# Layer-0 start-up: normalised-activation hi/lo split shared between the scalar and vector engines, with first weight split and load order rearranged

A Trainium2 kernel in raw Bass, reviewed for correctness before it was run.

## The reference

~~~python
import jax, jax.numpy as jnp
from jax import lax
import numpy as np
D_MODEL = 1024
BATCH = 1
SEQ = 256
DEPTH = 2
N_BRANCH = 4
MIX_W = 256
SGU_GROUPS = 4
SGU_CHUNK = 128
N_Q_HEADS = 4
N_KV_HEADS = 2
HEAD_DIM = 64
WINDOW = 128
ROT_DIM = HEAD_DIM // 4
ROPE_THETA = 500000.0
SHORT_CONV = 3
CONFORMER_CONV = 31
N_GROUPS = 4
EXPERTS_PER_GROUP = 4
N_EXPERTS = N_GROUPS * EXPERTS_PER_GROUP
TOP_K = 2
D_EXPERT = 256
EPS = 1e-6
IN_WIDTHS = (MIX_W, MIX_W,
             N_Q_HEADS * HEAD_DIM, N_KV_HEADS * HEAD_DIM, N_KV_HEADS * HEAD_DIM,
             MIX_W, MIX_W, MIX_W,
             MIX_W, MIX_W)
D_IN = sum(IN_WIDTHS)
kernel_name = 'hybrid_gated_branches_hier_moe'
def rmsnorm(x, g):
    xf = x.astype(jnp.float32)
    y = xf * lax.rsqrt(jnp.mean(xf * xf, axis=-1, keepdims=True) + EPS)
    return (y * g.astype(jnp.float32)).astype(x.dtype)
def layernorm(x, g, b):
    xf = x.astype(jnp.float32)
    mu = jnp.mean(xf, axis=-1, keepdims=True)
    xc = xf - mu
    var = jnp.mean(xc * xc, axis=-1, keepdims=True)
    y = xc * lax.rsqrt(var + EPS) * g.astype(jnp.float32) + b.astype(jnp.float32)
    return y.astype(x.dtype)
def causal_dwconv(x, w):
    k, c = w.shape
    return lax.conv_general_dilated(x, w[:, None, :], window_strides=(1,), padding=[(k - 1, 0)],
                                    dimension_numbers=('NWC', 'WIO', 'NWC'), feature_group_count=c)
def split_cols(p):
    outs, start = [], 0
    for w in IN_WIDTHS:
        outs.append(p[..., start:start + w])
        start += w
    return outs
def rope_tables(positions):
    inv = ROPE_THETA ** (-jnp.arange(0, ROT_DIM, 2, dtype=jnp.float32) / ROT_DIM)
    ang = positions.astype(jnp.float32)[..., None] * inv
    return jnp.cos(ang)[:, :, None, :], jnp.sin(ang)[:, :, None, :]
def apply_partial_rope(x, cos, sin):
    half = ROT_DIM // 2
    x1 = x[..., :half].astype(jnp.float32)
    x2 = x[..., half:ROT_DIM].astype(jnp.float32)
    rot = jnp.concatenate([x1 * cos - x2 * sin, x2 * cos + x1 * sin], axis=-1).astype(x.dtype)
    return jnp.concatenate([rot, x[..., ROT_DIM:]], axis=-1)
def sgu_mixer(u, v, ln_g, ln_b, w_s, b_s):
    bsz, s, _ = u.shape
    nc = s // SGU_CHUNK
    u = jax.nn.gelu(u)
    v = layernorm(jax.nn.gelu(v), ln_g, ln_b)
    vc = v.reshape(bsz, nc, SGU_CHUNK, SGU_GROUPS, MIX_W // SGU_GROUPS)
    causal = jnp.tril(jnp.ones((SGU_CHUNK, SGU_CHUNK), dtype=bool))
    w = jnp.where(causal[None], w_s, 0)
    z = jnp.einsum('gts,bnsgc->bntgc', w, vc) + b_s.T[None, None, :, :, None]
    return u * z.reshape(bsz, s, MIX_W)
def swa_sink_attention(q, k, v, qn_g, kn_g, sinks, cos, sin):
    bsz, s, _ = q.shape
    nb = s // WINDOW
    grp = N_Q_HEADS // N_KV_HEADS
    q = apply_partial_rope(rmsnorm(q.reshape(bsz, s, N_Q_HEADS, HEAD_DIM), qn_g), cos, sin)
    k = apply_partial_rope(rmsnorm(k.reshape(bsz, s, N_KV_HEADS, HEAD_DIM), kn_g), cos, sin)
    v = v.reshape(bsz, s, N_KV_HEADS, HEAD_DIM)
    qb = q.reshape(bsz, nb, WINDOW, N_KV_HEADS, grp, HEAD_DIM)
    def band(t):
        tb = t.reshape(bsz, nb, WINDOW, N_KV_HEADS, HEAD_DIM)
        prev = jnp.pad(tb, ((0, 0), (1, 0), (0, 0), (0, 0), (0, 0)))[:, :-1]
        return jnp.concatenate([prev, tb], axis=2)
    kb, vb = band(k), band(v)
    sc = jnp.einsum('bnqhgd,bnkhd->bnhgqk', qb, kb, preferred_element_type=jnp.float32) * (HEAD_DIM ** -0.5)
    qi = jnp.arange(WINDOW)[:, None]
    ki = jnp.arange(2 * WINDOW)[None, :]
    diff = qi + WINDOW - ki
    in_win = (diff >= 0) & (diff < WINDOW)
    first = (jnp.arange(nb) == 0)[:, None, None]
    valid = in_win[None] & ~(first & (ki < WINDOW)[None])
    sc = jnp.where(valid[None, :, None, None], sc, -jnp.inf)
    sink = sinks.astype(jnp.float32).reshape(N_KV_HEADS, grp)[None, None, :, :, None, None]
    m = jnp.maximum(jnp.max(sc, axis=-1, keepdims=True), sink)
    p = jnp.exp(sc - m)
    p = p / (jnp.sum(p, axis=-1, keepdims=True) + jnp.exp(sink - m))
    o = jnp.einsum('bnhgqk,bnkhd->bnqhgd', p.astype(vb.dtype), vb)
    return o.reshape(bsz, s, N_Q_HEADS * HEAD_DIM)
def short_conv_mixer(b_gate, c_gate, xin, w3):
    return c_gate * causal_dwconv(b_gate * xin, w3)
def conformer_conv(a, gate, w31, b31, cn_g, cn_b):
    y = a * jax.nn.sigmoid(gate)
    y = causal_dwconv(y, w31) + b31
    return jax.nn.silu(layernorm(y, cn_g, cn_b))
def mixing_block(h, cos, sin, w_in, sgu_ln_g, sgu_ln_b, sgu_w, sgu_b, q_norm_g, k_norm_g, sinks,
                 conv3_w, conv31_w, conv31_b, cnorm_g, cnorm_b, w_branch, w_gate, b_gate, w_o):
    bsz, s, _ = h.shape
    a_u, a_v, b_q, b_k, b_v, c_b, c_c, c_x, d_a, d_g = split_cols(h @ w_in)
    y_a = sgu_mixer(a_u, a_v, sgu_ln_g, sgu_ln_b, sgu_w, sgu_b)
    y_b = swa_sink_attention(b_q, b_k, b_v, q_norm_g, k_norm_g, sinks, cos, sin)
    y_c = short_conv_mixer(c_b, c_c, c_x, conv3_w)
    y_d = conformer_conv(d_a, d_g, conv31_w, conv31_b, cnorm_g, cnorm_b)
    ys = jnp.stack([y_a, y_b, y_c, y_d], axis=2)
    gates = jax.nn.sigmoid(h @ w_gate + b_gate).reshape(bsz, s, N_BRANCH, D_MODEL)
    merged = jnp.einsum('bsnc,ncd,bsnd->bsd', ys, w_branch, gates)
    return merged @ w_o
def hier_moe(h, w_group, b_group, w_expert, b_expert, w_e_gate, w_e_up, w_e_down):
    bsz, s, d = h.shape
    t = h.reshape(-1, d)
    g_logits = (t @ w_group + b_group).astype(jnp.float32)
    g_idx = jnp.argmax(g_logits, axis=-1)
    g_w = jnp.take_along_axis(jax.nn.softmax(g_logits, axis=-1), g_idx[:, None], axis=-1)
    e_logits = (t @ w_expert + b_expert).astype(jnp.float32).reshape(-1, N_GROUPS, EXPERTS_PER_GROUP)
    e_in = jnp.take_along_axis(e_logits, g_idx[:, None, None], axis=1)[:, 0]
    top_v, top_i = lax.top_k(e_in, TOP_K)
    top_w = jax.nn.softmax(top_v, axis=-1) * g_w
    expert_id = g_idx[:, None] * EXPERTS_PER_GROUP + top_i
    combine = jnp.sum(jax.nn.one_hot(expert_id, N_EXPERTS, dtype=jnp.float32) * top_w[..., None], axis=1)
    hid = jax.nn.silu(jnp.einsum('td,edf->tef', t, w_e_gate)) * jnp.einsum('td,edf->tef', t, w_e_up)
    out = jnp.einsum('tef,efd,te->td', hid, w_e_down, combine.astype(t.dtype))
    return out.reshape(bsz, s, d)
def setup_inputs(seed: int = 0) -> dict:
    key = jax.random.key(seed)
    ks = jax.random.split(key, 32)
    L = DEPTH
    f32 = jnp.float32
    def nrm(k, shape, scale):
        return jax.random.normal(k, shape, dtype=f32) * scale
    def gain(k, shape):
        return 1.0 + nrm(k, shape, 0.02)
    return {
        'x': nrm(ks[0], (BATCH, SEQ, D_MODEL), 1.0),
        'positions': jnp.broadcast_to(jnp.arange(SEQ, dtype=jnp.int32)[None], (BATCH, SEQ)),
        'norm1_g': gain(ks[1], (L, D_MODEL)),
        'w_in': nrm(ks[2], (L, D_MODEL, D_IN), D_MODEL ** -0.5),
        'sgu_ln_g': gain(ks[3], (L, MIX_W)),
        'sgu_ln_b': nrm(ks[4], (L, MIX_W), 0.02),
        'sgu_w': nrm(ks[5], (L, SGU_GROUPS, SGU_CHUNK, SGU_CHUNK), SGU_CHUNK ** -0.5),
        'sgu_b': gain(ks[6], (L, SGU_GROUPS, SGU_CHUNK)),
        'q_norm_g': gain(ks[7], (L, HEAD_DIM)),
        'k_norm_g': gain(ks[8], (L, HEAD_DIM)),
        'sinks': nrm(ks[9], (L, N_Q_HEADS), 0.5),
        'conv3_w': nrm(ks[10], (L, SHORT_CONV, MIX_W), SHORT_CONV ** -0.5),
        'conv31_w': nrm(ks[11], (L, CONFORMER_CONV, MIX_W), CONFORMER_CONV ** -0.5),
        'conv31_b': nrm(ks[12], (L, MIX_W), 0.02),
        'cnorm_g': gain(ks[13], (L, MIX_W)),
        'cnorm_b': nrm(ks[14], (L, MIX_W), 0.02),
        'w_branch': nrm(ks[15], (L, N_BRANCH, MIX_W, D_MODEL), MIX_W ** -0.5),
        'w_gate': nrm(ks[16], (L, D_MODEL, N_BRANCH * D_MODEL), D_MODEL ** -0.5),
        'b_gate': nrm(ks[17], (L, N_BRANCH * D_MODEL), 0.02),
        'w_o': nrm(ks[18], (L, D_MODEL, D_MODEL), D_MODEL ** -0.5),
        'norm2_g': gain(ks[19], (L, D_MODEL)),
        'w_group': nrm(ks[20], (L, D_MODEL, N_GROUPS), D_MODEL ** -0.5),
        'b_group': nrm(ks[21], (L, N_GROUPS), 0.01),
        'w_expert': nrm(ks[22], (L, D_MODEL, N_EXPERTS), D_MODEL ** -0.5),
        'b_expert': nrm(ks[23], (L, N_EXPERTS), 0.01),
        'w_e_gate': nrm(ks[24], (L, N_EXPERTS, D_MODEL, D_EXPERT), D_MODEL ** -0.5),
        'w_e_up': nrm(ks[25], (L, N_EXPERTS, D_MODEL, D_EXPERT), D_MODEL ** -0.5),
        'w_e_down': nrm(ks[26], (L, N_EXPERTS, D_EXPERT, D_MODEL), D_EXPERT ** -0.5),
    }
def reference(x, positions, norm1_g, w_in, sgu_ln_g, sgu_ln_b, sgu_w, sgu_b, q_norm_g, k_norm_g, sinks,
              conv3_w, conv31_w, conv31_b, cnorm_g, cnorm_b, w_branch, w_gate, b_gate, w_o,
              norm2_g, w_group, b_group, w_expert, b_expert, w_e_gate, w_e_up, w_e_down):
    cos, sin = rope_tables(positions)
    for l in range(DEPTH):
        h = rmsnorm(x, norm1_g[l])
        x = x + mixing_block(h, cos, sin, w_in[l], sgu_ln_g[l], sgu_ln_b[l], sgu_w[l], sgu_b[l],
                             q_norm_g[l], k_norm_g[l], sinks[l], conv3_w[l], conv31_w[l], conv31_b[l],
                             cnorm_g[l], cnorm_b[l], w_branch[l], w_gate[l], b_gate[l], w_o[l])
        h = rmsnorm(x, norm2_g[l])
        x = x + hier_moe(h, w_group[l], b_group[l], w_expert[l], b_expert[l],
                         w_e_gate[l], w_e_up[l], w_e_down[l])
    return x
_drawn_inputs = setup_inputs
def setup_inputs(seed=0):
    import zlib
    import numpy as np
    out = dict(_drawn_inputs(seed))
    spreads = {}
    factors = {'sgu_ln_g': 20.708,
     'sgu_ln_b': 13.836,
     'q_norm_g': 4.017,
     'k_norm_g': 6.623,
     'sinks': 69.518,
     'cnorm_g': 12.097,
     'cnorm_b': 12.986,
     'b_gate': 3.25,
     'b_group': 90.123,
     'b_expert': 20.924,
     'sgu_b': 5.951,
     'norm2_g': 3.518}
    for name, (base, spread) in spreads.items():
        noise = np.random.default_rng([zlib.crc32(name.encode()), seed]).standard_normal(out[name].shape)
        drawn = base * np.exp(spread * noise) if base else spread * noise
        out[name] = __import__('jax').numpy.asarray(drawn.astype(out[name].dtype))
    for name, factor in factors.items():
        out[name] = (out[name] * factor).astype(out[name].dtype)
    return out
~~~

## The kernel before

This version passed the check below.

Parts that the change does not touch are left out, as marked.

~~~python
from contextlib import ExitStack
import numpy as np
import concourse.bass as bass
from concourse import mybir
F32 = mybir.dt.float32
F32R = mybir.dt.float32r
I32 = mybir.dt.int32
ALU = mybir.AluOpType
ACT = mybir.ActivationFunctionType
AX = mybir.AxisListType.X
P = 128
EPS = 1e-6
ROPE_THETA = 500000.0
NEG = -1.0e30
RAW = 4
RAW_M = 6
PART = 4
UNIT = 2048
DMAS = 2
def trunk(nc, x_in, positions, norm1_g, w_in, sgu_ln_g, sgu_ln_b, sgu_w, sgu_b, q_norm_g, k_norm_g, sinks,
          conv3_w, conv31_w, conv31_b, cnorm_g, cnorm_b, w_branch, w_gate, b_gate, w_o,
          norm2_g, w_group, b_group, w_expert, b_expert, w_e_gate, w_e_up, w_e_down, out):
    DEPTH, D, D_IN = w_in.shape
    SEQ = x_in.shape[1]
    T = SEQ // P
    KT = D // P
    NBR, MIX = w_branch.shape[1], w_branch.shape[2]
    CT = MIX // P
    GS = sgu_w.shape[1]
    HD = q_norm_g.shape[1]
    NQ = sinks.shape[1]
    NKV = (D_IN - 7 * MIX - NQ * HD) // (2 * HD)
    NH = NQ + NKV
    ROT = HD // 4
    HALF = ROT // 2
    K3, K31 = conv3_w.shape[1], conv31_w.shape[1]
    NG = w_group.shape[2]
    NE = w_expert.shape[2]
    EPG = NE // NG
    F = w_e_gate.shape[3]
    FT = F // P
    NR = NG + NE
    assert (T, KT, CT, GS, NQ, NG, EPG, FT) == (2, 8, 2, 4, 4, 4, 4, 2) and SEQ == 256
    units_a = [("in", b, h) for b in range(4) for h in range(2)] + [("in_last", 4, h) for h in range(2)]
    GB = [0, 2, 4, 6, 1, 3, 5, 7]
# ... lines 46 to 52 left out
    PART_H = (0, 1, 2, 3, 1, 2)
    NA, NM = len(units_a), len(units_m)
    SKIP = NM - len(units_h)
    assert all(n % r == 0 for n, r in ((NA, RAW), (NA, PART), (NM, RAW_M), (NM, PART)))
    G0, O0 = 10, 32
    GQ = [n for n, u in enumerate(units_a) if u[0] == "gate_q"]
    YU = [n for n, u in enumerate(units_a) if u[0] == "branch"]
    AHEAD = PART - 1
# ... lines 61 to 86 left out
    with ExitStack() as ctx:
        def sb(name, shape, dt=F32):
            return ctx.enter_context(nc.sbuf_tensor(name, shape, dt))
        def raw_at(slot):
            return raw[:, slot, :] if slot < RAW else mid[:, (slot - RAW) * UNIT:(slot - RAW + 1) * UNIT]
        def sem(name):
            return ctx.enter_context(nc.semaphore(name))
# ... lines 94 to 123 left out
        NROW = K31 + 3 + K3
        rows = sb("rows", [NROW, MIX])
        BR = NBR * KT
# ... lines 127 to 181 left out
        tab = sb("tab", [P, 3, 10], I32)
        h_hi = a_hi[:, :].rearrange("p (k s) -> p k s", k=KT)
        h_lo = a_lo[:, :].rearrange("p (k s) -> p k s", k=KT)
        g_hi = y_lo[:, 2:4, :].rearrange("p a s -> p (a s)").rearrange("p (k s) -> p k s", k=KT)
# ... lines 186 to 217 left out
        Y_BANKS = ((4, 5), (6, 7), (4, 5), (6, 7), (1, 2), (3, 0), (4, 5), (6, 7))
        Y_AFTER = {2: 0, 3: 1, 6: 2, 7: 3}
        O_BANKS = ((1, 2), (3, 0))
        X_BANKS = ((6, 7), (4, 5))
        GT_BANKS = (6, 7, 2, 3, 0, 4, 5, 1)
        small_bank, cw_bank = 1, 2
        LG, RANK, COUNT, POSB = (0, 32), (64, 72), 80, 256
        bank = [ctx.enter_context(nc.psum_tensor(f"bank{i}", [P, 512], F32)) for i in range(8)]
# ... lines 226 to 228 left out
        unit_used = sem("unit_used")
        x_loaded, pos_loaded = [sem(f"x_loaded{t}") for t in range(T)], sem("pos_loaded")
        par_g = sem("par_g")
        par_a, par_r = sem("par_a"), sem("par_r")
        pool_consts = sem("pool_consts")
# ... lines 234 to 240 left out
        MAXP = NG + 3
        DVE_STEPS = 165
# ... lines 243 to 260 left out
        def _(sp):
            for t in range(T):
                sp.dma_start(x[:, t, :], x_in[0, P * t:P * t + P, :]).then_inc(x_loaded[t], 16)
            def norm_gains(l):
                sp.dma_start(g1[:, :], norm1_g[l].rearrange("(p c) -> p c", c=KT)).then_inc(par_g, 16)
            def mixer_parameters(l):
                sp.dma_start(lng[:, :], row(sgu_ln_g, l)).then_inc(par_a, 16)
# ... lines 268 to 288 left out
            def load_half(at, l, e0):
                for n, (kind, i, h) in enumerate(units_h):
# ... lines 291 to 293 left out
                    for j in range(2):
                        for q in range(2):
# ... lines 296 to 303 left out
                            sp.dma_start(d, s).then_inc(landed[slot], 16)
            def load(at, n, kind, i, h, l, e=None, first=False):
                slot = at.raw(n)
                if first and RAW <= n < RAW_M:
                    sp.wait_ge(S("y_lo_done"), 4 * (l + 1))
                else:
# ... lines 310 to 319 left out
                                                                       512 * i:512 * i + 256]
                    elif kind == "gate":
                        d = dst.rearrange("p (c m) -> p c m", c=4)[:, 2 * j:2 * j + 2, :]
                        s = w_gate[l].rearrange("(p c) m -> p c m", c=KT)[:, 4 * h + 2 * j:4 * h + 2 * j + 2,
                                                                         512 * i:512 * i + 512]
                    elif kind == "gate_q":
                        d = dst[:, 512 * j:512 * j + 512]
                        s = w_gate[l].rearrange("(p c) m -> p c m", c=KT)[:, 2 * h + j, 512 * i:512 * i + 512]
                    elif kind == "branch":
                        d = dst.rearrange("p (r m) -> p r m", m=256)[:, 4 * j:4 * j + 4, :]
                        s = w_branch[l].rearrange("n (c p) m -> p (n c) m", p=P)[:, 4 * j:4 * j + 4, 256 * i:256 * i + 256]
                    elif kind == "out":
                        d = dst[:, 1024 * j:1024 * j + 1024]
                        s = w_o[l, P * (i + j):P * (i + j + 1), :]
                    elif kind == "gu":
                        d = dst[:, 1024 * j:1024 * j + 1024].rearrange("p (c f) -> p c f", c=4)
                        w = (w_e_gate, w_e_up)[j]
                        s = w[l, e].rearrange("(p c) f -> p c f", c=KT)[:, 4 * h:4 * h + 4, :]
                    else:
                        d = dst[:, 1024 * j:1024 * j + 1024]
                        s = w_e_down[l, e, P * j:P * j + P, :]
                    sp.dma_start(d, s).then_inc(landed[slot], 16)
            def first_units(at, l, n0=0):
                for n in range(n0, AHEAD):
                    load(at, n, *units_a[n], l)
            load(At(0, 0, False), 0, *units_a[0], 0)
            norm_gains(0)
            first_units(At(0, 0, False), 0, 1)
            load(At(0, 0, False), AHEAD, *units_a[AHEAD], 0)
            sp.dma_start(posi[:, :], positions[0].rearrange("(t p) -> p t", p=P),
                         allow_slow_non_contiguous=True).then_inc(pos_loaded, 16)
            mixer_parameters(0)
            router_parameters(0)
            sp.wait_ge(S("tab_zero"), 1)
            for l in range(DEPTH):
                before = sp.value_load(tab[0:1, 0, 9:10], min_val=0, max_val=DEPTH * MAXP) if l else 0
                at = At(l, before, False)
                for n in range(AHEAD if l else AHEAD + 1, NA):
                    load(at, n, *units_a[n], l)
                at = At(l, before, True)
                for n, (kind, i, h) in enumerate(units_m):
                    load(at, n, kind, i, h, l, i, first=True)
                with sp.Fori(1, NG - 1) as g:
                    at = At(l, before + g, True)
                    for n, (kind, i, h) in enumerate(units_m):
                        load(at, n, kind, i, h, l, g * EPG + i)
                sp.wait_ge(S("tab_ready"), l + 1)
                lastp = sp.value_load(tab[0:1, 0, 7:8], min_val=NG, max_val=MAXP - 1)
                with sp.Fori(NG - 1, lastp) as p:
                    e0 = sp.value_load(tab[0:1, 1, bass.ds(p, 1)], min_val=0, max_val=NE - 2)
                    load_half(At(l, before + p, True, True), l, e0)
                load_half(At(l, before + lastp, True, True), l, NE - 2)
                npass = sp.value_load(tab[0:1, 0, 8:9], min_val=NG + 1, max_val=MAXP)
                if l < DEPTH - 1:
                    nxt = l + 1
# ... lines 375 to 385 left out
            sp.wait_ge(par_a, 16 * 14 * DEPTH)
            sp.wait_ge(par_g, 16 * DEPTH)
            sp.wait_ge(par_r, 16 * 5 * DEPTH)
            sp.wait_ge(stored, 16 * 2 * T)
# ... lines 390 to 457 left out
        @block.scalar
        def _(act):
            a = nc.scalar
            def hi(at, n, ring=None):
                slot = at.raw(n)
                act.wait_ge(landed[slot], at.landed(n))
                act.wait_ge(unit_used, at.ring(n) if ring is None else ring)
                w = width(n, at.moe)
                a.activation(w_hi[:, at.part(n), 0:w], raw_at(slot)[:, 0:w], ACT.Copy).then_inc(hi_done, at.count(n))
            def used(at, n):
                act.wait_ge(unit_used, at.unit(n) + PART + 1)
            def pass_tokens(half, slot, inc=1):
                a.activation(g_hi[:, 4 * half:4 * half + 4, :], xg[:, 4 * half:4 * half + 4, bass.ds(slot, P)],
                             ACT.Copy).then_inc(S("gp_hi"), inc)
            def square(t, h):
                a.activation(sq_dump[:, t, 512 * h:512 * h + 512], x[:, t, 512 * h:512 * h + 512], ACT.Square,
                             scale=float(D ** -0.5), accum_out=ssqh[:, t, h:h + 1]).then_inc(S("n1_ssq"), 1)
            def columns_apart():
                a.activation(xn[:, 1, :, :], x[:, 1, :].rearrange("q (p c) -> q c p", c=KT), ACT.Copy).then_inc(S("n1_xa"), 1)
            act.wait_ge(pool_consts, 1)
            a.activation(warm[:, 0:1], ones[0:1, 0:1], ACT.Square)
            act.wait_ge(S("ssq_zero"), 1)
            for t in range(T):
                act.wait_ge(x_loaded[t], 16)
                a.activation(sq_dump[:, t, :], x[:, t, :], ACT.Square, scale=float(D ** -0.5),
                             accum_out=ssqh[:, t, 0:1]).then_inc(S("n1_ssq"), 2)
            columns_apart()
            act.wait_ge(S("tab_zero"), 1)
            for l in range(DEPTH):
                act.wait_ge(par_g, 16 * (l + 1))
                for k in range(KT):
                    act.wait_ge(S("n1_t"), 4 * l + k % 4 + 1)
                    if k >= 4:
                        act.wait_ge(S("h_lo_done"), KT * l + k - 3)
                    a.activation(h_hi[:, k, :], bank[4 + k % 4][:, 256 * (k // 4):256 * (k // 4) + 256], ACT.Identity,
                                 scale=g1[:, k:k + 1]).then_inc(S("h_hi_done"), 1)
                    if l == 0 and k == 2:
                        hi(At(0, 0, False), 0)
                before = act.value_load(tab[0:1, 0, 9:10], min_val=0, max_val=DEPTH * MAXP) if l else 0
                at = At(l, before, False)
                if l == 0:
                    hi(at, 1)
                hi(at, 2)
                if l == 0:
                    hi(at, AHEAD)
                    act.wait_ge(S("angles"), 1)
                    a.activation(cos_sin[:, :, :, :], rope[:, 0, 0:2, 0:2, :], ACT.Sin).then_inc(S("rope_ready"), 1)
                for n in range(AHEAD if l else AHEAD + 1, 6):
                    hi(at, n)
                used(at, 1)
                a.activation(u_t[:, :], bank[0][:, :], ACT.Gelu_apprx_tanh).then_inc(S("win_act"), 1)
                for t in range(T):
                    last = a.activation(v_n[:, t, :], bank[1][:, MIX * t:MIX * t + MIX], ACT.Gelu_apprx_tanh,
                                        accum_out=v_mu[:, t:t + 1])
                last.then_inc(S("win_act"), 1)
                hi(at, 6)
                hi(at, 7)
                used(at, 3)
                for t in range(T):
                    a.activation(qkv[:, t, :], bank[2 + t][:, :], ACT.Copy).then_inc(S("win_act"), 1)
                hi(at, 8)
                hi(at, 9)
                hi(at, 10)
                used(at, 5)
                a.activation(c_b[:, :, :].rearrange("p c s -> p (c s)"), bank[0][:, :], ACT.Copy).then_inc(S("win_act"), 1)
# ... lines 523 to 530 left out
                def gate(i):
# ... lines 532 to 535 left out
                    for f in range(4):
                        if i == 6 and f == 0:
                            act.wait_ge(S("o_done"), l + 1)
                        k = 4 * h + f
# ... lines 540 to 582 left out
                act.wait_ge(S("dln_done"), l + 1)
                a.activation(dn[1], dn[1], ACT.Exp, scale=-0.5).then_inc(S("dr0_done"), 1)
                act.wait_ge(S("dx_done"), l + 1)
                for c in range(CT):
                    a.activation(d_sig[:, c, :], d_acc[:, c, :], ACT.Silu, bias=cols[:, c, K31 + 2:K31 + 3],
                                 scale=cols[:, c, K31 + 1:K31 + 2]).then_inc(S("yd_done"), 1)
                act.wait_ge(S("yd_done"), CT * (l + 1))
                a.activation(y_hi[:, 3, :], d_sig[:, :, :].rearrange("p c s -> p (c s)"), ACT.Copy).then_inc(S("y_hi_done"), 1)
# ... lines 591 to 593 left out
                def merged_hi(k):
                    used(at, GQ[k // 2])
                    act.wait_ge(S("m_sum"), KT * l + k + 1)
                    a.activation(h_hi[:, k, :], prod[:, k % 2, 2, :], ACT.Copy).then_inc(S("m_hi_done"), 1)
                hi(at, 27)
                gate(6)
# ... lines 600 to 618 left out
                def square_mid(t, h):
                    act.wait_ge(S("x_mid"), 4 * l + 2 * t + h + 1)
                    a.activation(sq_dump[:, t, 512 * h:512 * h + 512], x[:, t, 512 * h:512 * h + 512], ACT.Square,
                                 scale=float(D ** -0.5), accum_out=ss2[:, t, h:h + 1]).then_inc(S("n2_ssq"), 1)
                def rows_hi(t, s0, s1):
                    a.activation(xt_hi[t][:, :, s0:s1], x[:, t, KT * s0:KT * s1].rearrange("q (p c) -> q c p", c=KT),
# ... lines 625 to 649 left out
                for t in range(T):
                    a.activation(diag[:, t, :], ident[:, :], ACT.Identity, scale=r1[:, 17, t:t + 1]).then_inc(S("diag_done"), 1)
                act.wait_ge(S("count_done"), l + 1)
                a.activation(cnt[:, 0:2, :].rearrange("p i g -> p (i g)"), bank[small_bank][:, COUNT:COUNT + 2 * NG],
                             ACT.Copy).then_inc(S("cnt_read"), 1)
                act.wait_ge(par_r, 16 * 5 * (l + 1))
                def first_tokens(k):
                    act.wait_ge(S("g_tp"), KT * l + k + 1)
                    a.activation(g_hi[:, k, :], bank[GT_BANKS[k]][:, 0:P], ACT.Identity,
                                 scale=g2[:, k:k + 1]).then_inc(S("g0_hi"), 1)
                def keep_tokens(k):
                    act.wait_ge(S("g0_lo"), KT * l + k + 1)
                    a.activation(xg[:, k, :], bank[GT_BANKS[k]][:, :], ACT.Identity,
                                 scale=g2[:, k:k + 1]).then_inc(S("g_act"), 1)
                for k in range(4):
                    first_tokens(k)
# ... lines 666 to 676 left out
                def expert_pass(at, PP, tile_next, next_slot, first, half_next=False):
                    ahead = At(l, PP + 1, True, half_next)
                    def silu(e):
                        act.wait_ge(unit_used, at.unit((1, 3, 6, 9)[e]) + PART + 1)
                        if not first and e == 0:
                            act.wait_ge(S("rcur_done"), PP + 1)
                        a.activation(sil[:, e % 2, :], bank[6 + e % 2][:, 0:F], ACT.Silu,
                                     scale=rslot[:, 0:1] if first else rcur).then_inc(S("sil_done"), 1)
                    def hidden(e):
                        act.wait_ge(S("hid_tp"), EPG * PP + e + 1)
# ... lines 687 to 724 left out
                def half_pass(at, PP, tile_next, next_slot, final):
                    ahead = At(l, PP + 1, True, not final)
                    def silu(e):
                        act.wait_ge(unit_used, at.unit((1, 3)[e]) + PART + 1)
                        if e == 0:
                            act.wait_ge(S("rcur_done"), PP + 1)
                        a.activation(sil[:, e, :], bank[6 + e][:, 0:F], ACT.Silu, scale=rcur).then_inc(S("sil_done"), 2)
                    def hidden(e):
                        act.wait_ge(S("hid_tp"), EPG * PP + 2 * e + 2)
# ... lines 734 to 760 left out
                with act.Fori(NG - 1, lastp) as p:
                    tile_next = act.value_load(tab[0:1, 0, bass.ds(p + 1, 1)], min_val=0, max_val=NG - 1)
                    half_pass(At(l, before + p, True, True), before + p, bass.ds(tile_next, 1), tile_next * P, False)
                half_pass(At(l, before + lastp, True, True), before + lastp, None, None, True)
                if l < DEPTH - 1:
                    for i in range(2 * T):
# ... lines 767 to 770 left out
        def _(dve):
# ... lines 772 to 793 left out
            def rstd_rows(l):
# ... lines 795 to 798 left out
                def diagonal(t):
                    dve.wait_ge(S("n1_rs"), T * l + t + 1)
                    v.tensor_scalar(diag[:, t, :], ident[:, :], rs1[:, t:t + 1], None, ALU.mult).then_inc(S("n1_d"), 1)
                v.tensor_copy(xn[:, 0, :, :], x[:, 0, :].rearrange("q (p c) -> q c p", c=KT)).then_inc(S("n1_x"), 1)
                mean_square_in(0)
# ... lines 804 to 809 left out
            dve.wait_ge(pool_consts, 3)
            dve.wait_ge(x_loaded[0], 16)
            rstd_rows(0)
            def rope_angles():
                dve.wait_ge(pos_loaded, 16)
                ang = rope[:, 0, 0:2, 0:2, :]
                cyc = rope[:, 1, 0:2, 0:2, :]
                posf = v_mu
                step.do(v.tensor_copy(posf[:, :], posi[:, :]))
                inv = [float(np.float32(ROPE_THETA ** (-2.0 * j / ROT))) for j in range(HALF)]
                for j in range(HALF):
                    step.do(v.tensor_scalar(ang[:, 1, :, j], posf[:, :], inv[j], None, ALU.mult))
                step.do(v.tensor_scalar(cyc[:, 1], ang[:, 1], float(np.float32(1 / (2 * np.pi))), None, ALU.mult))
                step.do(v.tensor_scalar(cyc[:, 0], cyc[:, 1], 0.25, None, ALU.add))
                big = float(1.5 * 2 ** 23)
                step.do(v.tensor_scalar(cyc, cyc, big, None, ALU.add))
                step.do(v.tensor_scalar(cyc, cyc, big, None, ALU.subtract))
                step.do(v.tensor_copy(ang[:, 0], ang[:, 1]))
                c1 = 6.28125
                c2 = float(np.float32(np.floor((2 * np.pi - c1) * 2 ** 20) / 2 ** 20))
                c3 = float(np.float32(2 * np.pi - c1 - c2))
                for c in (c1, c2, c3):
                    step.do(v.scalar_tensor_tensor(out=ang, in0=cyc, scalar=-c, in1=ang, op0=ALU.mult, op1=ALU.add))
                step.do(v.tensor_scalar(ang[:, 0], ang[:, 0], float(np.float32(np.pi / 2)), None, ALU.add))
                pi = float(np.float32(3.1415925))
                v.tensor_scalar(ang, ang, pi, -pi, ALU.min, ALU.max).then_inc(S("angles"), 1)
            def first_tables():
                dve.wait_ge(pool_consts, 27)
                step.do(v.memset(tab_f[:, 0, NG - 1:MAXP], float(NG - 1)))
                step.do(v.memset(tab_f[:, 1:3, NG - 1:MAXP], float(EPG * (NG - 1))))
            for l in range(DEPTH):
                for k in range(KT):
                    dve.wait_ge(S("h_hi_done"), KT * l + k + 1)
                    v.scalar_tensor_tensor(out=h_lo[:, k, :], in0=bank[4 + k % 4][:, 256 * (k // 4):256 * (k // 4) + 256],
                                           scalar=g1[:, k:k + 1], in1=h_hi[:, k, :].bitcast(F32),
                                           op0=ALU.mult, op1=ALU.subtract).then_inc(S("h_lo_done"), 1)
                    if l == 0 and k == 2:
                        lo(At(0, 0, False), 0)
                before = dve.value_load(tab[0:1, 0, 9:10], min_val=0, max_val=DEPTH * MAXP) if l else 0
                at = At(l, before, False)
                lo(at, 1)
                lo(at, 2)
                if l == 0:
                    lo(at, 3)
                    rope_angles()
                    first_tables()
                    n_first = step.n
                step.at(n_first + DVE_STEPS * l)
                if l:
                    lo(at, 3)
                lo(at, 4)
                lo(at, 5)
                dve.wait_ge(S("sgw_tp"), l + 1)
                v.tensor_tensor(sgw_t[:, :, :], bank[4][:, :].rearrange("p (g t) -> p g t", g=GS),
                                bc(upto[:, :], [P, GS, P], 1), ALU.mult).then_inc(S("sgw_done"), 1)
                dve.wait_ge(S("cols_tp"), l + 1)
                v.tensor_copy(pcols[:, :], bank[5][:, 0:CT * NROW + BR + KT]).then_inc(S("cols_done"), 1)
                dve.wait_ge(par_r, 16 * 5 * (l + 1))
                dve.wait_ge(S("cols_done"), l + 1)
                v.tensor_tensor(wrs[:, :, :], wr[:, :, :], bc(g2c, [P, KT, NR], 2), ALU.mult).then_inc(S("wrs_done"), 1)
                dve.wait_ge(S("win_act"), 7 * l + 2)
                step.do(v.tensor_scalar(v_mu[:, :], v_mu[:, :], -1.0 / MIX, None, ALU.mult))
                for t in range(T):
                    step.do(v.tensor_scalar(v_n[:, t, :], v_n[:, t, :], v_mu[:, t:t + 1], None, ALU.add))
                v_sq = y_tmp[:, :].rearrange("p (t c) -> p t c", t=T)
                step.do(v.tensor_tensor(v_sq, v_n[:, :, :], v_n[:, :, :], ALU.mult))
# ... lines 876 to 927 left out
                for k in range(K3):
                    for c in range(CT):
                        w = cols[:, c, K31 + 3 + k:K31 + 4 + k]
                        src = bx[:, c, k:k + SEQ]
                        if k == 0:
                            last = v.tensor_scalar(yc[:, c, :], src, w, None, ALU.mult)
                        else:
                            last = v.scalar_tensor_tensor(out=yc[:, c, :], in0=src, scalar=w, in1=yc[:, c, :],
# ... lines 936 to 970 left out
                step.do(v.tensor_tensor(st[:, 3, :, :], bc(snk[:, :], [P, T, NQ], 1), st[:, 0, :, :], ALU.subtract))
                v.tensor_scalar(st[:, 1, :, :], st[:, 0, :, :], -1.0, None, ALU.mult).then_inc(S("mx_done"), 1)
                lo(at, 16)
                lo(at, 17)
# ... lines 975 to 1015 left out
                def merged_low(k):
                    dve.wait_ge(S("m_hi_done"), KT * l + k + 1)
                    v.tensor_tensor(h_lo[:, k, :], prod[:, k % 2, 2, :], h_hi[:, k, :].bitcast(F32),
                                    ALU.subtract).then_inc(S("m_lo_done"), 1)
                def merge(k):
# ... lines 1021 to 1109 left out
                def select(t):
                    v.tensor_scalar(sel[:, t, :], iota[:, :], pos[:, t:t + 1], None, ALU.is_equal).then_inc(S("sel_done"), 1)
                dve.wait_ge(S("o_half"), l + 1)
                add_mid(0, 0)
# ... lines 1114 to 1130 left out
                wi = lambda i: bc(widx[:, i, :], [P, T, NG], 1)
                v.tensor_scalar(r1[:, 2, :], gm, -1.0, None, ALU.mult).then_inc(S("gm_done"), 1)
                dve.wait_ge(S("goh_done"), T * (l + 1))
                step.do(v.tensor_tensor(lq[:, :, :], widx[:, 3:5, :], bc(goh[:, 1, :], [P, 2, NG], 1), ALU.mult))
# ... lines 1135 to 1197 left out
                def pass_table():
                    dve.wait_ge(S("cnt_read"), l + 1)
                    step.do(v.tensor_tensor(cnt[:, 0, :], cnt[:, 0, :], cnt[:, 1, :], ALU.add))
                    step.do(v.tensor_scalar(cnt[:, 2:4, :], cnt[:, 0:2, :], float(P), None, ALU.is_gt))
                    step.mark(v.tensor_reduce(tab_f[:, 1, 8:9], cnt[:, 2:4, :].rearrange("p i g -> p (i g)"), AX, ALU.add))
                    step.do(v.tensor_tensor(over, over_t[:, :, :, :], bc(cnt[:, 2:4, :], [P, 3, 2, NG], 1), ALU.mult))
                    step.mark(v.tensor_scalar(tab_f[:, 0, 7:8], tab_f[:, 1, 8:9], float(NG), None, ALU.add))
                    step.do(v.tensor_reduce(over_s, over, AX, ALU.add))
                    step.mark(v.tensor_tensor(tab_f[:, :, NG - 1:NG + 1], over_s, over_0[:, :, :], ALU.add))
                    step.do(v.tensor_scalar(tab_f[:, 0, 8:9], tab_f[:, 0, 7:8], 1.0, None, ALU.add))
                    step.do(v.tensor_tensor(tab_f[:, 0, 9:10], tab_f[:, 0, 9:10], tab_f[:, 0, 8:9], ALU.add))
                    v.tensor_copy(tab[:, :, :], tab_f[:, :, :]).then_inc(S("tab_ready"), 1)
                dve.wait_ge(S("cw_read"), l + 1)
                cwf2 = cwt.rearrange("p q e -> p (q e)")
                def expert_pass(at, PP, g, tile_next, first, half_next=False):
# ... lines 1213 to 1250 left out
                    else:
                        dve.wait_ge(S("posb_read"), l + 1)
                    v.tensor_scalar(sel_t, posb[:, :], icol[:, g:g + 1], None, ALU.is_equal)
                    result_lo(PP)
                def result_lo(PP):
# ... lines 1256 to 1260 left out
                def half_pass(at, PP, tile, tile_next, weights, final):
# ... lines 1262 to 1284 left out
                    dve.wait_ge(S("scattered"), PP)
                    v.tensor_scalar(sel_t, posb[:, :], icol[:, tile], None, ALU.is_equal)
                    if not final:
                        lo(ahead, 1)
# ... lines 1289 to 1299 left out
                with dve.Fori(NG - 1, lastp) as p:
# ... lines 1301 to 1303 left out
                    half_pass(At(l, before + p, True, True), before + p, bass.ds(tile, 1), tile_next * P,
                              [bass.ds(cw + e, 1) for e in range(2)], False)
                half_pass(At(l, before + lastp, True, True), before + lastp, slice(NG - 1, NG), None,
                          [slice(NE - 2 + e, NE - 1 + e) for e in range(2)], True)
                for i in range(2 * T):
# ... lines 1309 to 1319 left out
        def _(pe):
# ... lines 1321 to 1329 left out
                s = at.part(n)
                return [w[:, s, :].rearrange(shape, **kw) for w in (w_hi, w_lo)]
            def both(pair, *ix):
                return [w[(slice(None),) + ix] for w in pair]
            def keep_warm(b, n):
                for _ in range(n):
                    mm(bank[b][:, 0:P], ones[:, :], ones[:, :], start=True, stop=True)
            H = [h_hi, h_lo]
            pe.wait_ge(pool_consts, 3)
            pe.wait_ge(S("zero_done"), 1)
            pe.wait_ge(S("tab_zero"), 1)
            for l in range(DEPTH):
                keep_warm(4, 14 if l else 11)
                def scaled_turn(t, k):
                    c = 256 * (k // 4) + P * t
                    return mm(bank[4 + k % 4][:, c:c + P], xn[:, t, k, :], diag[:, t, :], start=True, stop=True,
                              skip_group_check=True)
                pe.wait_ge(S("n1_x"), l + 1)
                if l == 0:
                    pe.wait_ge(S("n1_d"), 1)
                    for k in range(KT):
                        scaled_turn(0, k)
                    pe.wait_ge(S("n1_xa"), 1)
                    pe.wait_ge(S("n1_d"), T)
                    for k in range(4):
                        scaled_turn(1, k)
                        scaled_turn(1, k + 4).then_inc(S("n1_t"), 1)
                    keep_warm(3, 6)
                else:
                    pe.wait_ge(S("n1_xa"), l + 1)
                    pe.wait_ge(S("n1_d"), T * (l + 1))
                    for k in range(4):
                        for kk in (k, k + 4):
                            for t in range(T):
                                last = scaled_turn(t, kk)
                        last.then_inc(S("n1_t"), 1)
                before = pe.value_load(tab[0:1, 0, 9:10], min_val=0, max_val=DEPTH * MAXP) if l else 0
                at = At(l, before, False)
                def parameter_columns():
                    if l == 0:
                        pe.wait_ge(pool_consts, 27)
                    pe.wait_ge(par_a, 16 * 14 * (l + 1))
                    for g in range(GS):
                        last = tp(bank[4][:, P * g:P * g + P], sgw[:, g, :], ident[:, :])
                    last.then_inc(S("sgw_tp"), 1)
                    for c in range(CT):
                        last = tp(bank[5][:, NROW * c:NROW * c + NROW], rows[:, P * c:P * c + P], ident[0:NROW, 0:NROW])
                    last = tp(bank[5][:, CT * NROW:CT * NROW + BR + KT], brow[:, :], ident[0:BR + KT, 0:BR + KT])
                    last.then_inc(S("cols_tp"), 1)
                def tokens(job, b2, k, t, first, last, col=0, n=512, shared=False):
                    return three(bank[job][:, col:col + n], both(H, k, slice(P * t, P * t + P)), b2, first, last, shared)
                def channels(job, wp, k, kk, f, first, last):
                    fb = f % 2
                    return three(bank[job][:, 256 * fb:256 * fb + 256], both(wp, kk, slice(P * f, P * f + P)),
                                 both(H, k), first and fb == 0, last, True)
                def first_products(at, n, h, wp):
                    ks = [4 * h + kk for kk in range(4)]
                    pe.wait_ge(hi_done, at.unit(n) + 1)
                    for kk, k in enumerate(ks):
                        pe.wait_ge(S("h_lo_done"), KT * l + k + 1)
                        for hp in H:
                            for f in range(2):
                                mm(bank[0][:, 256 * f:256 * f + 256], wp[0][:, kk, P * f:P * f + P], hp[:, k, :],
                                   start=k == 0 and f == 0 and hp is h_hi, stop=False, skip_group_check=True)
                            for t in range(T):
                                mm(bank[1][:, 256 * t:256 * t + 256], hp[:, k, P * t:P * t + P], wp[0][:, kk, 256:512],
                                   start=k == 0 and t == 0 and hp is h_hi, stop=False, skip_group_check=True)
                    ready(at, n)
                    for kk, k in enumerate(ks):
                        for f in range(2):
                            mm(bank[0][:, 256 * f:256 * f + 256], wp[1][:, kk, P * f:P * f + P], h_hi[:, k, :],
                               start=False, stop=k == KT - 1, skip_group_check=True)
                        for t in range(T):
                            last = mm(bank[1][:, 256 * t:256 * t + 256], h_hi[:, k, P * t:P * t + P], wp[1][:, kk, 256:512],
                                      start=False, stop=k == KT - 1, skip_group_check=True)
                    return last
                for b in range(4):
                    for h in range(2):
                        n = 2 * b + h
                        if h == 0 and b >= 2:
                            pe.wait_ge(S("win_act"), 7 * l + 2 * (b - 1))
                        if n == 2:
                            parameter_columns()
                        wp = parts(at, n, "p (c m) -> p c m", c=4)
                        if l == 0 and b == 0:
                            first_products(at, n, h, wp).then_inc(unit_used, 1)
                            continue
                        ready(at, n)
                        for kk in range(4):
                            k = 4 * h + kk
                            fi, la = k == 0, k == KT - 1
                            if b == 0:
# ... lines 1422 to 1424 left out
                                for t in range(T):
                                    last = tokens(1, both(wp, kk, slice(256, 512)), k, t, fi and t == 0, la,
                                                  256 * t, 256, True)
                            elif b == 1:
# ... lines 1429 to 1435 left out
                for h in range(2):
                    ready(at, 8 + h)
                    wp = [w[:, 0:4, :] for w in parts(at, 8 + h, "p (c m) -> p c m", c=8)]
                    for kk in range(4):
                        for f in range(2):
                            last = channels(0, wp, 4 * h + kk, kk, f, h == 0 and kk == 0, 4 * h + kk == KT - 1)
                    last.then_inc(unit_used, 1)
                def gate_free(b, i):
                    if b == 0 and i == 0:
                        pe.wait_ge(S("win_act"), 7 * l + 6)
                    elif b == 0:
                        pe.wait_ge(S("win_dve"), 2 * l + 1)
                    elif b == 1 and i == 0:
                        pe.wait_ge(S("win_dve"), 2 * l + 2)
                    elif b == 1:
# ... lines 1451 to 1453 left out
                def gate_unit(b, n, k0, tiles):
                    ready(at, n)
                    wp = parts(at, n, "p (c m) -> p c m", c=4)
                    for kk in range(tiles):
                        k = k0 + kk
                        for f in range(4):
                            if k == 0 and f % 2 == 0:
                                gate_free(b, f // 2)
                            last = channels((2 * b + f // 2 + 1) % 4, wp, k, kk, f, k == 0, k == KT - 1)
# ... lines 1463 to 1535 left out
                Y = [y_hi, y_lo]
# ... lines 1537 to 1701 left out
                G = [g_hi, g_lo]
                HD_ = [hd_hi, hd_lo]
# ... lines 1704 to 1818 left out
_INS = ['x', 'positions', 'norm1_g', 'w_in', 'sgu_ln_g', 'sgu_ln_b', 'sgu_w', 'sgu_b', 'q_norm_g', 'k_norm_g', 'sinks',
        'conv3_w', 'conv31_w', 'conv31_b', 'cnorm_g', 'cnorm_b', 'w_branch', 'w_gate', 'b_gate', 'w_o',
        'norm2_g', 'w_group', 'b_group', 'w_expert', 'b_expert', 'w_e_gate', 'w_e_up', 'w_e_down']
def kernel(**inputs):
# ... lines 1823 to 1826 left out
    for name in _INS:
        a = np.ascontiguousarray(inputs[name])
        arrays[f"in_{name}"] = a
        args.append(nc.dram_tensor(f"in_{name}", a.shape, mybir.dt.from_np(a.dtype), kind="ExternalInput").ap())
    args.append(nc.dram_tensor("out_x", inputs["x"].shape, F32, kind="ExternalOutput").ap())
# ... lines 1832 to 1835 left out
~~~

## The change

The change shortens the start of the first layer. The vector engine produces the first two rounded activation tiles `h_hi` itself, so the scalar engine can split weight unit 0 right after `columns_apart()` and then start at tile 2. Weight units after the first are held back until both halves of `x` have landed, so they do not compete with `x` for DMA bandwidth. The PE warm-up filler is trimmed to fit the shorter gap.

~~~diff
--- before.py
+++ after.py
@@ -343,8 +343,9 @@
                 for n in range(n0, AHEAD):
                     load(at, n, *units_a[n], l)
             load(At(0, 0, False), 0, *units_a[0], 0)
             norm_gains(0)
+            sp.wait_ge(x_loaded[1], 16)
             first_units(At(0, 0, False), 0, 1)
             load(At(0, 0, False), AHEAD, *units_a[AHEAD], 0)
             sp.dma_start(posi[:, :], positions[0].rearrange("(t p) -> p t", p=P),
                          allow_slow_non_contiguous=True).then_inc(pos_loaded, 16)
@@ -481,19 +482,18 @@
                 act.wait_ge(x_loaded[t], 16)
                 a.activation(sq_dump[:, t, :], x[:, t, :], ACT.Square, scale=float(D ** -0.5),
                              accum_out=ssqh[:, t, 0:1]).then_inc(S("n1_ssq"), 2)
             columns_apart()
+            hi(At(0, 0, False), 0)
             act.wait_ge(S("tab_zero"), 1)
             for l in range(DEPTH):
                 act.wait_ge(par_g, 16 * (l + 1))
-                for k in range(KT):
+                for k in range(0 if l else 2, KT):
                     act.wait_ge(S("n1_t"), 4 * l + k % 4 + 1)
                     if k >= 4:
                         act.wait_ge(S("h_lo_done"), KT * l + k - 3)
                     a.activation(h_hi[:, k, :], bank[4 + k % 4][:, 256 * (k // 4):256 * (k // 4) + 256], ACT.Identity,
-                                 scale=g1[:, k:k + 1]).then_inc(S("h_hi_done"), 1)
-                    if l == 0 and k == 2:
-                        hi(At(0, 0, False), 0)
+                                 scale=g1[:, k:k + 1]).then_inc(S("h_hi_done"), 3 if l == 0 and k == 2 else 1)
                 before = act.value_load(tab[0:1, 0, 9:10], min_val=0, max_val=DEPTH * MAXP) if l else 0
                 at = At(l, before, False)
                 if l == 0:
                     hi(at, 1)
@@ -838,13 +838,20 @@
                 step.do(v.memset(tab_f[:, 0, NG - 1:MAXP], float(NG - 1)))
                 step.do(v.memset(tab_f[:, 1:3, NG - 1:MAXP], float(EPG * (NG - 1))))
             for l in range(DEPTH):
                 for k in range(KT):
-                    dve.wait_ge(S("h_hi_done"), KT * l + k + 1)
+                    if l == 0 and k < 2:
+                        dve.wait_ge(par_g, 16)
+                        dve.wait_ge(S("n1_t"), k + 1)
+                        v.tensor_scalar(h_hi[:, k, :], bank[4 + k][:, 0:256], g1[:, k:k + 1], None,
+                                        ALU.mult).then_inc(S("h_hi_first"), 1)
+                        dve.wait_ge(S("h_hi_first"), k + 1)
+                    else:
+                        dve.wait_ge(S("h_hi_done"), KT * l + k + 1)
                     v.scalar_tensor_tensor(out=h_lo[:, k, :], in0=bank[4 + k % 4][:, 256 * (k // 4):256 * (k // 4) + 256],
                                            scalar=g1[:, k:k + 1], in1=h_hi[:, k, :].bitcast(F32),
                                            op0=ALU.mult, op1=ALU.subtract).then_inc(S("h_lo_done"), 1)
-                    if l == 0 and k == 2:
+                    if l == 0 and k == 3:
                         lo(At(0, 0, False), 0)
                 before = dve.value_load(tab[0:1, 0, 9:10], min_val=0, max_val=DEPTH * MAXP) if l else 0
                 at = At(l, before, False)
                 lo(at, 1)
@@ -1353,9 +1360,9 @@
                     pe.wait_ge(S("n1_d"), T)
                     for k in range(4):
                         scaled_turn(1, k)
                         scaled_turn(1, k + 4).then_inc(S("n1_t"), 1)
-                    keep_warm(3, 6)
+                    keep_warm(3, 4)
                 else:
                     pe.wait_ge(S("n1_xa"), l + 1)
                     pe.wait_ge(S("n1_d"), T * (l + 1))
                     for k in range(4):
~~~

## The check

The check is the build for the chip, then a run in the instruction-level simulator with its race detector on. The run must end, and the outputs must be finite and agree with the reference within bounds. The ways it can end:

A. it passes
B. a data race: two accesses to the same memory (SBUF, PSUM or DRAM) that nothing orders, a PSUM bank conflict among them
C. a semaphore race: a wait that different increments can meet, or an increment or clear that is not ordered with a wait and can change what the wait sees
D. deadlock or hang: instructions wait on each other for ever, whether the build finds the cycle, the simulator stops, or the run times out
E. NaN or inf turns up in an output or on the way
F. wrong values: finite, but they differ from the reference by more than the check allows
G. a read of memory that was never written or still holds another tile's data, or an access out of bounds
H. the build refuses the kernel: no space, an operand or instruction that the hardware rules do not allow, or a check of the builder such as low-precision accumulation
I. the chip stops the program with an error

## The review, before the run

**`h_hi_done` counts.** In layer 0 the scalar engine now runs k = 2..7. The increments are 3 at k = 2 and 1 for each of k = 3..7, which is 8 = KT. The vector engine waits for `KT * l + k + 1`, so 3 at k = 2, 4 at k = 3, up to 8 at k = 7. Layer 1 starts from 8 with eight single increments, as before.

The jump from 0 to 3 says nothing about tiles 0 and 1. That would hurt a consumer that waits only on `h_hi_done`. The one visible waiter is the vector engine, which wrote those tiles itself earlier in program order.

**`h_hi` tiles 0 and 1.** The vector engine writes them and then reads them back in the `h_lo` instruction. The Trainium skill's VectorE page says a same-engine read after write needs a semaphore. Here `.then_inc(S("h_hi_first"), 1)` and `dve.wait_ge(S("h_hi_first"), k + 1)` supply it, with counts 1 and 2, in layer 0 only.

PE reads the tiles after `pe.wait_ge(S("h_lo_done"), KT * l + k + 1)`. That follows the `h_lo` instruction and hence the `h_hi` write.

**PSUM banks 4 to 7.**
- PE puts `n1_t` on `scaled_turn(1, k + 4)`, the last write to bank 4+k. All t = 0 turns come earlier. The vector engine waits for `n1_t` ≥ k + 1 before reading bank 4 or 5.
- The scalar engine first reads bank 6 at k = 2 and bank 7 at k = 3. It returns to bank 4 at k = 4 after `h_lo_done` ≥ 1 and to bank 5 at k = 5 after ≥ 2. By then both vector reads of each bank are over.
- Banks 6 and 7 keep the old order: scalar read, `h_hi_done`, vector read, `h_lo_done`. No two engines share a bank at once.
- `parameter_columns()` rewrites banks 4 and 5 only after units 0 and 1, which waited for all eight `h_lo_done`.
- `keep_warm(3, 4)` only drops filler matmuls into bank 3.

**`g1`.** The vector engine has its own `dve.wait_ge(par_g, 16)` before its first read. At that point only `norm_gains(0)` has been issued. The layer-1 reload must already follow the layer-0 `h_lo` reads, which use `g1` too.

**Scalar `hi` of unit 0.** It waits for `landed[slot]` and the initial `unit_used` credit. Unit 0 is issued before the new SP wait, so it cannot be blocked by it. Previously `hi` ran after `n1_t` ≥ 3, while PE could still be reading `xn` and `diag` for k = 3 and 7, so an alias of those with `w_hi` part 0 would already have raced. The order of `hi_done` increments is still units 0, 1, 2. The `At` argument is static, so no `tab` value is needed before `tab_zero`.

**Deadlock.** SP's `sp.wait_ge(x_loaded[1], 16)` depends only on a DMA it has already issued. `n1_ssq` and `n1_xa` are signalled before the moved `hi`, so DVE and PE can reach `n1_t`.

The vector `lo` of unit 0 now follows k = 3, which needs scalar k = 3 and nothing later. Scalar k = 7 needs `h_lo_done` ≥ 4, given before that `lo`. PE's `first_products` needs the first four `h_lo_done`, then `ready`. The chain has no cycle.

**Numerics and operands.** `tensor_scalar` reads one PSUM input and a [P, 1] SBUF scalar, a legal form. The product is the one `ACT.Identity` with `scale=g1` made. The following `h_lo` subtracts the stored `h_hi`, so any difference in rounding is carried by the low part. The vector engine already writes `h_lo`, a matmul operand paired with `h_hi`. The slice `bank[4 + k][:, 0:256]` equals the general formula for k < 2. The new instructions bypass `step`, so `DVE_STEPS` stays valid.

**Least trusted.** The elided definition of `S` (a new name must be accepted), the source of the initial `unit_used` credit, and whatever last touched `w_hi` part 0 before the earlier `hi`. No visible line contradicts them.

A 88%, B 4%, C 2%, D 2%, E 0.5%, F 1.5%, G 0.5%, H 1%, I 0.5%

Forecast: A.

## The result

The version passed the check. It also gave the right result on a Trainium2 chip.

## An earlier try

An earlier version of this change failed with a semaphore race:

~~~text
SemaphoreRace: SP (I-59) waits for semaphore $100 landed0 >= 16, which can be met by SP (I-55) (incremented it to 16) and also by SP (I-56) (incremented it to 32): on hardware the wait may pass after either.
~~~

From that version to this one:

~~~diff
--- before.py
+++ after.py
@@ -338,19 +338,19 @@
                     else:
                         d = dst[:, 1024 * j:1024 * j + 1024]
                         s = w_e_down[l, e, P * j:P * j + P, :]
                     sp.dma_start(d, s).then_inc(landed[slot], 16)
             def first_units(at, l, n0=0):
                 for n in range(n0, AHEAD):
                     load(at, n, *units_a[n], l)
             load(At(0, 0, False), 0, *units_a[0], 0)
             norm_gains(0)
-            sp.wait_ge(landed[0], 16)
+            sp.wait_ge(x_loaded[1], 16)
             first_units(At(0, 0, False), 0, 1)
             load(At(0, 0, False), AHEAD, *units_a[AHEAD], 0)
             sp.dma_start(posi[:, :], positions[0].rearrange("(t p) -> p t", p=P),
                          allow_slow_non_contiguous=True).then_inc(pos_loaded, 16)
             mixer_parameters(0)
             router_parameters(0)
             sp.wait_ge(S("tab_zero"), 1)
             for l in range(DEPTH):
                 before = sp.value_load(tab[0:1, 0, 9:10], min_val=0, max_val=DEPTH * MAXP) if l else 0
~~~

## Which parts matter

Each of these was run through the same check:

- the change without its part at lines 347 to 347 (from `first_units(At(0, 0, False), 0, 1)`) of the kernel before: passed the check
- the change without its part at lines 493 to 495 (from `scale=g1[:, k:k + 1]).then_inc(S("h_hi_done"), 1)`) of the kernel before: failed with a data race ("RaceCondition: Single-core race (core 0) / WRITE(w_hi) without proper synchronization with prior op WRITE(w_hi) which is Activation instruction #5, but this WRITE is only synchronized with Activation instructions through #4. / Prior Instruction I-1227 : ACT Activation wait:S[unit_used]>=1 out=[dt.float32r@w_hi_set:[[8192, 128], [1, 2048]]] in=[dt.float32@raw_set:[[8192, 128], [1, 2048]], 0, 1, 0] func=ActivationFunctionType.Copy  update:S[hi_done]++1")
- the change without its part at lines 842 to 842 (from `dve.wait_ge(S("h_hi_done"), KT * l + k + 1)`) of the kernel before: read memory that it had not written, or went out of bounds ("RuntimeError: Attempt to read data for sbuf tensor a_hi (id: 11) accessed memory that's uninitialized")

## Why

**The weight-load wait.** `sp.wait_ge(x_loaded[1], 16)` waits on a semaphore that one DMA raises once: the `x` loop gives each `t` its own `x_loaded[t]` and one `.then_inc(x_loaded[t], 16)`. Only that DMA can meet the wait.

The earlier try used `sp.wait_ge(landed[0], 16)`. The tool named two DMAs, I-55 taking `landed0` to 16 and I-56 taking it to 32, and said either could meet the wait. The Trainium skill's page "DMA: Bandwidth & Descriptors" explains why: DMAs in flight finish in no fixed order, so 16 on a shared semaphore names no particular one.

The new wait names the semaphore of the second half of `x` only. That is harmless, because readers of `x` wait for themselves, as in `act.wait_ge(x_loaded[t], 16)`. With the wait taken out the check still passed, so the pass does not depend on it.

**`h_hi` tiles 0 and 1.** The scalar engine's loop starts at k = 2 in layer 0, so until `merged_hi` reuses `h_hi` only the vector engine's `v.tensor_scalar(h_hi[:, k, :], ...)` writes these tiles. With that part left out, the old wait for `h_hi_done` ≥ 1 is met once the scalar engine's k = 2 raises the count to 3, yet tile 0 has no writer. The run failed with an uninitialised read of `a_hi`, of which `h_hi` is a view.

The old `h_hi_done` wait also carried two orders from the scalar engine: `g1` loaded, and the bank written by PE. The new branch states both itself, with `dve.wait_ge(par_g, 16)` and `dve.wait_ge(S("n1_t"), k + 1)`. Its write is ordered before its own read by `dve.wait_ge(S("h_hi_first"), k + 1)`. Leaving out any one of these three waits was not run.

**The count of `h_hi_done`.** Layer 0 gives 3 at k = 2 and 1 at each of k = 3 to 7, which is 8. The vector engine's waits for 3 to 8 then name the right tile.

Suppose the 3 were 1 and nothing else changed. The scalar engine would end the layer's tiles at 6, while the vector engine's k = 6 waits for 7. The scalar engine's next increments of `h_hi_done` in the printed code come in layer 1 behind products that need this `h_lo`. By count that is a hang; it was not run.

**One split of unit 0.** `hi(At(0, 0, False), 0)` moved ahead of the loop and was deleted inside it. With the deletion and the 3 undone together, unit 0 is split twice. The race detector reported two unordered writes to `w_hi`, the prior one being Activation instruction #5. Counted from the code, that is the moved `hi`: the warm-up, two squares and `columns_apart()` come before it. This run stopped at the race, so it does not test the increment of 3 by itself.

**Banks 4 and 5.** The scalar engine comes back to bank 4 at k = 4 after `h_lo_done` ≥ 1, and to bank 5 at k = 5 after ≥ 2. Each count follows both vector reads of that bank.

**Not settled.** The shorter `keep_warm`, the later vector `lo` of unit 0, and the two moves of `hi` and `lo` taken singly were not run alone. Nothing shown says whether the start became faster.

## On a chip

This version also gave the right result on a Trainium2 chip, as the result states. A simulator pass alone leaves the chip's real timing open. For the vector engine's read of its own fresh `h_hi`, the Trainium skill's page "VectorE: DVE Perf Modes" reports stale same-engine reads without a semaphore, and `h_hi_first` is that semaphore. One correct chip run is not every timing.

## The review in hindsight

The forecast was right. The step that decided it was the ownership and count of the `h_hi` tiles: "The jump from 0 to 3 says nothing about tiles 0 and 1", followed by the check that the vector engine wrote those tiles itself. The run without the vector branch confirmed it, since the count was met and the memory was unwritten. The sum to 8 and the return to banks 4 and 5 were also worked with numbers.

There is one real gap. For the new SP wait the review checked only deadlock: it "depends only on a DMA it has already issued". It did not count how many DMAs raise `x_loaded[1]`. That count, one DMA of 16, is what separates this wait from the earlier try on `landed[0]`, and it stands in the loop over `t` at the top of the SP code. The chance of 2% for C was therefore right without its reason being shown.

The intent also says weights wait for "both halves" of `x`. The line waits for the second half's semaphore alone. No result depends on that.

## What to carry to other kernels

When a wait is added on a DMA semaphore, count every DMA that raises it: a value that any of several DMAs in flight can supply names none of them. When work moves from one engine to another, list what the old wait carried besides its own count, and find the new line for each: the operand loaded, the bank written, the tile written. After an increment is enlarged to cover moved work, check that the skipped tiles still have a writer, and that a moved instruction is gone from its old place.
